# A change to a kernel

A Trainium2 kernel in raw Bass. Each change is traced through the code before it is run; then its result is given, and at the end why.

## The inputs

From the reference program:

~~~python
D_MODEL = 1024
BATCH = 1
SEQ = 1024
DEPTH = 1
DEC_BATCH = 8
DEC_SEQ = 1
PAST_LEN = 4096
PAGE_SIZE = 128
H_A = 4
DK_A = 32
DV_A = 2 * DK_A
W_A = H_A * DV_A
Q_BLOCK = 128
D_LRU = D_MODEL // 2
N_LRU_BLOCKS = 8
LRU_BLOCK = D_LRU // N_LRU_BLOCKS
CONV_W = 4
LRU_C = 8.0
H_C = 4
DH_C = 64
W_C = H_C * DH_C
DIL_PATTERNS = ((128, 1), (512, 4), (2048, 16))
MAX_WINDOW = 2048
D_MIX = W_A + D_LRU + W_C
SPLIT_SIZES = (W_A, W_A, W_A, W_A, D_LRU, D_LRU, W_C, W_C, W_C, W_C)
D_IN = sum(SPLIT_SIZES)
RMS_EPS = 1e-6
kernel_name = "hymba_diffattn_rglru_dilated_step"
_drawn_inputs = setup_inputs
def setup_inputs(seed: int = 0) -> dict:
    key = jax.random.key(seed)
    ks = jax.random.split(key, 26)
    n_pages = PAST_LEN // PAGE_SIZE
    n_used = DEC_BATCH * n_pages
    n_pool = n_used + max(1, n_used // 4)
    w_buf = min(MAX_WINDOW, PAST_LEN)
    page_table = jax.random.permutation(ks[0], n_pool)[:n_used].reshape(DEC_BATCH, n_pages).astype(jnp.int32)
    u = jax.random.uniform(ks[1], (DEPTH, D_LRU), jnp.float32, 0.9, 0.999)
    a0 = u ** (1.0 / LRU_C)
    lru_lambda = jnp.log(a0) - jnp.log1p(-a0)
    return {
        "x_prompt": _normal(ks[2], (BATCH, SEQ, D_MODEL)),
        "x_sample": _normal(ks[3], (DEC_BATCH, DEC_SEQ, D_MODEL)),
        "cache_a_k": _normal(ks[4], (DEPTH, n_pool, PAGE_SIZE, H_A, 2 * DK_A)),
        "cache_a_v": _normal(ks[5], (DEPTH, n_pool, PAGE_SIZE, H_A, DV_A)),
        "state_conv": _normal(ks[6], (DEPTH, DEC_BATCH, CONV_W - 1, D_LRU)),
        "state_lru": _normal(ks[7], (DEPTH, DEC_BATCH, D_LRU), 0.5),
        "cache_c_k": _normal(ks[8], (DEPTH, DEC_BATCH, w_buf, H_C, DH_C)),
        "cache_c_v": _normal(ks[9], (DEPTH, DEC_BATCH, w_buf, H_C, DH_C)),
        "page_table": page_table,
        "ln_pre": 1.0 + _normal(ks[10], (DEPTH, D_MODEL), 0.05),
        "ln_post": 1.0 + _normal(ks[11], (DEPTH, D_MODEL), 0.05),
        "w_in": _normal(ks[12], (DEPTH, D_MODEL, D_IN), D_MODEL ** -0.5),
        "w_out": _normal(ks[13], (DEPTH, D_MIX, D_MODEL), D_MIX ** -0.5),
        "lam_q1": _normal(ks[14], (DEPTH, DK_A), 0.1),
        "lam_k1": _normal(ks[15], (DEPTH, DK_A), 0.1),
        "lam_q2": _normal(ks[16], (DEPTH, DK_A), 0.1),
        "lam_k2": _normal(ks[17], (DEPTH, DK_A), 0.1),
        "subln_g": 1.0 + _normal(ks[18], (DEPTH, DV_A), 0.05),
        "conv_w": _normal(ks[19], (DEPTH, CONV_W, D_LRU), CONV_W ** -0.5),
        "conv_b": _normal(ks[20], (DEPTH, D_LRU), 0.01),
        "w_rgate": _normal(ks[21], (DEPTH, N_LRU_BLOCKS, LRU_BLOCK, LRU_BLOCK), LRU_BLOCK ** -0.5),
        "b_rgate": _normal(ks[22], (DEPTH, D_LRU), 0.01),
        "w_igate": _normal(ks[23], (DEPTH, N_LRU_BLOCKS, LRU_BLOCK, LRU_BLOCK), LRU_BLOCK ** -0.5),
        "b_igate": _normal(ks[24], (DEPTH, D_LRU), 0.01),
        "lru_lambda": lru_lambda,
    }
def setup_inputs(seed=0):
    import zlib
    import numpy as np
    out = dict(_drawn_inputs(seed))
    spreads = {}
    factors = {'lam_q1': 3.442,
     'lam_k1': 8.0,
     'lam_q2': 8.0,
     'lam_k2': 5.517,
     'b_rgate': 22.058,
     'b_igate': 8.0}
    for name, (base, spread) in spreads.items():
        noise = np.random.default_rng([zlib.crc32(name.encode()), seed]).standard_normal(out[name].shape)
        drawn = base * np.exp(spread * noise) if base else spread * noise
        out[name] = __import__('jax').numpy.asarray(drawn.astype(out[name].dtype))
    for name, factor in factors.items():
        out[name] = (out[name] * factor).astype(out[name].dtype)
    return out
~~~

## The kernel

This version passes the check below. Parts that the changes do not touch are left out, as marked.

~~~python
from contextlib import ExitStack
import concourse.bass as bass
from concourse import mybir
P = 128
S = 1024
NB = 8
SW = S + NB
D = 1024
KT = D // P
HA, DKA = 4, 32
HC, DHC = 4, 64
HCA = 2 * HA
W_BR = 256
DL = 512
PAGES, PAGE = 32, 128
QPP = P // PAGES
PPP = PAGE // QPP
CH = 4
NCH = PPP // CH
NK = NB * NCH
SCALE_A, SCALE_C = DKA ** -0.5, DHC ** -0.5
# ... lines 22 to 24 left out
CW = SW // 3
# ... lines 26 to 28 left out
ACT = mybir.ActivationFunctionType
# ... lines 30 to 36 stand in the diff
TI = {n: t for t, n in enumerate(NAMES)}
KEPT = ["qa0", "qa1", "qc0", "qc1", "ka0", "ka1", "kc0", "kc1", "xb0", "xb1", "xb2", "xb3"]
PASSING = [n for n in NAMES if n not in KEPT]
GATES = [n for n in NAMES if n[0] == "g"]
# ... lines 41 to 56 left out
K_AT = {k_step(n): n for n in range(NK)}
# ... lines 58 to 84 stand in the diff
TURNS = [j for j in JOBS if j[1] == "turn"]
assert len(JOB_AT) == len(JOBS)
# ... lines 87 to 93 stand in the diff
YS_AT = {51 + i + i // 4: i for i in range(8)}
assert PSTEPS + 2 * SAMPLE_AT > max(PICK_AT) and SAMPLE_AT + 15 < min(YS_AT)
# ... lines 96 to 107 left out
def build(nc, a, o):
    with ExitStack() as ctx:
        def sem(name):
            return ctx.enter_context(nc.semaphore(name))
        top = [0]
        def at(name, shape, dt=F32):
            size = 4
            for n in shape[1:]:
                size *= n
            size = -(-size // 32) * 32
            t = nc.alloc_sbuf_tensor_at(name, shape, dt, offset=top[0])
            top[0] += size
            return t
# ... lines 121 to 124 left out
        xh, xl = at("xh", [P, KT, SW], F32R), at("xl", [P, KT, SW], F32R)
# ... lines 126 to 132 left out
        PT = [at(f"PT{i}", [P, NQ, P]) for i in range(2)]
        assert top[0] <= x_end
        top[0] = base
        mh, ml = at("mh", [P, KT, SW], F32R), at("ml", [P, KT, SW], F32R)
# ... lines 137 to 145 stand in the diff
        mask_a, mask_c = at("mask_a", [P, S]), at("mask_c", [P, S])
        TMP = [at(f"TMP{i}", [P, SW]) for i in range(4)]
        v_base = top[0]
        top[0] += 2 * 4 * S
        wo = [at("wo0", [P, 2, D], F32R)]
# ... lines 151 to 157 stand in the diff
        sc = [at(f"sc{i}", [P, PPP, HCA]) for i in range(2)]
        ex = [at(f"ex{i}", [P, PPP, HCA]) for i in range(2)]
        qrep = [at(f"qrep{i}", [P, W_BR]) for i in range(2)]
        acc = at("acc", [P, W_BR])
        acc_c = at("acc_c", [P, W_BR])
# ... lines 163 to 170 left out
        lru_x, lru_e = at("lru_x", [P, S]), at("lru_e", [P, S])
# ... lines 172 to 182 left out
        wo.append(at("wo5", [P, 2, D], F32R))
        top[0] = k_base
        wo.append(at("wo6", [P, 2, D], F32R))
        top[0] = s_end
        p_base = top[0]
# ... lines 188 to 195 stand in the diff
        g_pre = at("g_pre", [P, D])
# ... lines 197 to 200 left out
        assert top[0] <= p_end
        top[0] = nat_base
# ... lines 203 to 208 stand in the diff
        x_res = [at(f"x_res{i}", [P, D]) for i in range(2)]
        top[0] = v_base - 4 * SW
        g_post = at("g_post", [P, D])
        top[0] = p_end
        us = at("us", [P, NT, NB])
# ... lines 214 to 227 left out
        ident = at("ident", [P, P])
# ... lines 229 to 234 left out
        pT = at("pT", [P, 4, 8])
# ... lines 236 to 245 left out
        c4 = at("c4", [P, 4])
        nc4 = at("nc4", [P, 4])
        sp = at("sp", [P, 6, 4])
# ... lines 249 to 256 left out
        ps = ctx.enter_context(nc.psum_tensor("ps", [P, 8, 512], F32))
        flat = ps[:].rearrange("p b n -> p (b n)")
        MB, JB, RB, VB = 4, 5, 6, 7
# ... lines 260 to 265 left out
        ck = a["cache_a_k"].rearrange("l n (q r) h d -> (l n q) (r h d)", q=QPP)
# ... lines 267 to 271 left out
        nat_out = {n: t.rearrange("l b (s p) h d -> p (l b s) (h d)", p=P)
# ... lines 273 to 276 left out
        mask_in = sem("mask_in")
# ... lines 278 to 290 stand in the diff
        gate_out = [sem(f"gate_out{i}") for i in range(3)]
# ... lines 292 to 302 left out
        early, early_out = sem("early"), sem("early_out")
        squares = sem("squares")
        roots = sem("roots")
        xn_done = sem("xn_done")
        x_turned = sem("x_turned")
        xh_done, xl_done = sem("xh_done"), sem("xl_done")
        wh_done, wl_done = sem("wh_done"), sem("wl_done")
# ... lines 310 to 315 left out
        k_used = sem("k_used")
# ... lines 317 to 337 left out
        lru_a, lru_om, lru_rt = sem("lru_a"), sem("lru_om"), sem("lru_rt")
        lru_h, lru_mix = sem("lru_h"), sem("lru_mix")
        lru_sq = sem("lru_sq")
        lru_xi, lru_in, lru_last = sem("lru_xi"), sem("lru_in"), sem("lru_last")
        sq_done, nrm_done = sem("sq_done"), sem("nrm_done")
        mix_c = sem("mix_c")
        smix = sem("smix")
        tail_out = sem("tail_out")
        s_conv, ys_part = sem("s_conv"), sem("ys_part")
        sxh_done, sxl_done, ys_out = sem("sxh_done"), sem("sxl_done"), sem("ys_out")
# ... lines 348 to 366 left out
        def passing_free(eng, name):
            i = PASSING.index(name)
            if i >= 3:
                before = PASSING[i - 3]
                if before[0] == "v":
                    eng.wait_ge(job, JOB_NO["turn", before, 1] + 1)
# ... lines 373 to 396 left out
        def stage1_over(eng):
# ... lines 398 to 400 left out
            eng.wait_ge(job_out, len(JOBS))
# ... lines 402 to 411 left out
        def _(sp):
# ... lines 413 to 416 left out
            def load_x(i):
                if i >= 3:
                    sp.wait_ge(xn_done, i - 2)
# ... lines 420 to 423 left out
            def load_w(t):
                if t >= 2:
                    sp.wait_ge(wl_done, t - 1)
# ... lines 427 to 430 left out
            sp.dma_start(ident[:], a["c_ident"]).then_inc(first_in, 16)
# ... lines 432 to 438 left out
                  .then_inc(pages_in, 16)
# ... lines 440 to 446 stand in the diff
                sp.dma_start(qrep[b][:], q_d[0, b].partition_broadcast(P)).then_inc(q_in[b], 16)
# ... lines 448 to 466 left out
            assert n_const[0] == NCONST, n_const
            cs = cn_s[0]
            sp.dma_start(cs[:, 0:2, :], a["state_conv"][0][:, 1:3, :]).then_inc(misc_out, 16)
# ... lines 470 to 475 stand in the diff
                    load_w(t + 2)
                if step == (NT - 2) * KT + 2:
                    sp.wait_ge(wl_done, NT - 1)
                    sp.dma_start(mask_a[:], a["c_mask_a"]).then_inc(mask_in, 16)
                if step == (NT - 1) * KT + 2:
                    sp.wait_ge(wl_done, NT)
                    sp.dma_start(mask_c[:], a["c_mask_c"]).then_inc(late_in, 16)
                ji = JOB_AT.get(step - 1)
                if ji is not None:
# ... lines 485 to 492 stand in the diff
                        n = (("qa", "ka"), ("va", "vc"), ("qc", "kc"), None)[arg]
                        if n is None:
                            sp.dma_start(cs[:, 2, :], r[:]).then_inc(rows_out[1], 16)
                        else:
                            for i, m in enumerate(n):
# ... lines 498 to 500 left out
                                sp.dma_start(dst, r[:, i * W_BR:(i + 1) * W_BR]).then_inc(rows_out[arg % 2], 16)
# ... lines 502 to 510 left out
                    if k == "tail" and arg == 3:
                        sp.wait_ge(job_out, ji + 1)
                        sp.dma_start(cn_p[0, 0], tail).then_inc(tail_out, 16)
                n = K_AT.get(step - 1)
                if n is not None and n % NCH == NCH - 1 and 2 <= n // NCH + 2 < NB:
# ... lines 516 to 522 stand in the diff
                if b is not None:
# ... lines 524 to 527 left out
                b = C_STEP.get(step - 1)
                if b is not None:
                    if b >= 2:
# ... lines 531 to 537 stand in the diff
                                 allow_slow_non_contiguous=True).then_inc(misc_out, 16)
                if kt == 1 and t >= 1 and t - 1 < NT and NAMES[t - 1] in STORED:
                    sp.wait_ge(gated, gate_no(t - 1, 2))
                    i = slot_of(NAMES[t - 1])
                    sp.dma_start(gate_d[GATE_AT[NAMES[t - 1]]], passing[i][:]).then_inc(gate_out[i], 16)
            sp.wait_ge(proj, ALL_CHUNKS)
            def load_wo(k):
                if k < 2:
                    sp.wait_ge(split_done, 16)
# ... lines 547 to 553 stand in the diff
                h, q = UNITS[u] if u < NU else (8, 0)
                if u == UNITS.index((HA, 2)):
                    sp.wait_ge(scored, ITEM_NO["s", UNITS.index((HA, 1)), 0] + 1)
                    sp.wait_ge(split_done, 8)
                    sp.dma_start(v_c[:], nat_out["vc"]).then_inc(vc_nat_in, 16)
# ... lines 559 to 563 left out
                if u in NORM_AT:
# ... lines 565 to 569 left out
                    sp.dma_start(TMP[2][:], gate_d[GATE_AT[f"ga{p}"]]).then_inc(norm_gate_in, 16)
                if u == MIX_C_AT - 4:
                    sp.wait_ge(lru_h, 4)
                    sp.dma_start(TMP[3][:], gate_d[GATE_AT["gc0"]]).then_inc(c_gate_in[0], 16)
                if u - 4 in NORM_AT and NORM_AT[u - 4] == 1:
                    sp.wait_ge(scored, ITEM_NO["norm", 1, 0] + 1)
                    sp.dma_start(TMP[0][:], gate_d[GATE_AT["gc1"]]).then_inc(c_gate_in[1], 16)
            sp.wait_ge(mix_c, 1)
            sp.dma_start(g_post[:], a["ln_post"][0].partition_broadcast(P)).then_inc(gpost_in, 16)
            for f in range(4):
                sp.dma_start(lr_s[0].rearrange("b (f p) -> f p b", p=P)[f], w1[:, 11, NB * f:NB * (f + 1)],
                             allow_slow_non_contiguous=True).then_inc(misc_out, 16)
            sp.wait_ge(ml_done, 6)
            def load_res(i):
# ... lines 584 to 587 left out
                sp.dma_start(x_res[i % 2][0:P if s < NQ else NB, :], src).then_inc(res_in[i % 2], 16)
# ... lines 589 to 604 left out
        def _(pool):
            n_link = [0]
            def link(ins):
                n_link[0] += 1
                ins.then_inc(pool_link, 1)
                pool.wait_ge(pool_link, n_link[0])
            def split_w(t):
                pool.wait_ge(wh_done, t + 1)
                if t >= 2:
                    pool.wait_ge(proj, 3 * (t - 1))
# ... lines 615 to 626 stand in the diff
                b, c = divmod(m, NCH)
                pool.indirect_dma_start(vbuf[m % 3][:].rearrange("p s d -> p (s d)"), None, cv,
                                        bass.IndirectOffsetOnAxis(ap=index[:, b:b + 1], axis=0),
                                        element_offset=c * CH * W_BR).then_inc(v_in[m % 3], 16)
# ... lines 631 to 652 stand in the diff
                    pool.wait_ge(job, JOB_NO["cpv", NB - 1, 0] + 1)
# ... lines 654 to 665 left out
            for step in range(PSTEPS):
                t, kt = divmod(step, KT)
# ... lines 668 to 679 stand in the diff
                    pool.wait_ge(gated, gate_no(TI[g], 2))
                    pool.tensor_tensor(h[:, 0:S], h[:, 0:S], passing[slot_of(g)][:, 0:S], ALU.mult).then_inc(lru_mix, 1)
                if step in SPLIT_AT:
                    split_pair(0, SPLIT_AT.index(step))
            for u in range(NU):
# ... lines 685 to 689 left out
                if u in NORM_AT:
                    p = NORM_AT[u]
                    t = tile_of[f"qa{p}"]
                    pool.wait_ge(core_out, 2 * NQ * (p + 1))
# ... lines 694 to 696 left out
                    pool.tensor_tensor(TMP[0][:, 0:S], t[:, 0:S], t[:, 0:S], ALU.mult).then_inc(sq_done, 1)
# ... lines 698 to 702 left out
                if u == MIX_C_AT:
                    t = tile_of["qc0"]
                    pool.wait_ge(core_out, 6 * NQ)
                    pool.wait_ge(c_gate_in[0], 16)
                    pool.tensor_tensor(t[:, 0:S], t[:, 0:S], TMP[3][:, 0:S], ALU.mult).then_inc(mix_c, 1)
        @block.scalar
        def _(act):
            n_link = [0]
            def link(ins):
                n_link[0] += 1
                ins.then_inc(act_link, 1)
                act.wait_ge(act_link, n_link[0])
            def split_w(t):
# ... lines 716 to 718 left out
                act.activation(wh[t % 2][:], wraw[t % 2][:], ACT.Copy).then_inc(wh_done, 1)
            def x_high(i):
                s = X_ORDER[i]
                w = P if s < NQ else NB
                for h in range(2):
# ... lines 724 to 726 left out
                    act.activation(xh[:, 4 * h:4 * h + 4, s * P:s * P + w], src, ACT.Copy).then_inc(xh_done, 1)
            act.wait_ge(setup_done, 1)
            for i, s in enumerate(X_ORDER):
# ... lines 730 to 736 left out
                act.activation(rstd[0:n, i:i + 1], ss[0:n, i:i + 1], ACT.Sqrt, bias=eps[0:n, 0:1], scale=1.0 / D)\
                    .then_inc(roots, 1)
                if i in (1, 2):
                    split_w(i - 1)
# ... lines 741 to 751 stand in the diff
                d, k = dest(t), kind(t)
                if k != "kept":
# ... lines 754 to 765 stand in the diff
            def job_evac(ji):
                _, k, arg, h = JOBS[ji]
                act.wait_ge(job, ji + 1)
                if k == "param":
                    ins = act.activation(pT[:], ps[:, JB, 0:32].rearrange("p (f n) -> p f n", n=8), ACT.Copy)
# ... lines 771 to 785 left out
                elif k == "gate":
                    w, k0 = h // 2, (h % 2) * 512
                    if arg >= 1 and h == 0:
                        act.wait_ge(lru_in, arg)
                    if arg >= 1 and h == 2:
                        act.wait_ge(lru_h, arg)
                    ins = act.activation((lru_r, lru_x)[w][:, k0:k0 + 512], ps[:, JB, :], ACT.Tanh,
# ... lines 793 to 801 stand in the diff
                    act.wait_ge(acc_zero, 2)
                    if arg >= 1:
                        act.wait_ge(picked_c, arg)
                    for i in range(3):
                        ins = act.activation(acc_c[32 * i:32 * i + HC, :], ps[32 * i:32 * i + HC, JB, 0:W_BR], ACT.Copy)
                ins.then_inc(job_out, 1)
            def sample_events(step):
# ... lines 809 to 821 left out
                if step in PICK_AT:
                    b = PICK_AT[step]
                    act.wait_ge(picked, b + 1)
                    act.activation(res_a[:, b, :], ps[:, RB, 0:24], ACT.Copy).then_inc(res_done, 1)
                b = C_STEP.get(step - 9)
                if b is not None:
# ... lines 828 to 831 left out
                    act.activation(ex_c[b % 2][:], sc_c[b % 2][:], ACT.Exp, scale=SCALE_C).then_inc(exc_done, 1)
                b = C_STEP.get(step - 15)
                if b is not None:
                    act.wait_ge(picked_c, b + 1)
                    act.activation(res_c[:, b, :], ps[:, RB, 32:44], ACT.Copy).then_inc(res_c_done, 1)
            def lru_events(step):
                f = LRU_START.get(step)
                if f is not None:
                    x = tile_of[f"xb{f}"]
                    act.wait_ge(evac, 3 * (TI[f"xb{f}"] + 1))
# ... lines 842 to 868 stand in the diff
                    act.wait_ge(v_used, NCH * (b - 1))
                    act.wait_ge(ds_done, b - 1)
                act.activation(ex[b % 2][:], sc[b % 2][:], ACT.Exp, scale=SCALE_A).then_inc(ex_done, 1)
            for step in range(PSTEPS + 8):
                t, kt = divmod(step, KT)
                if kt == 0:
# ... lines 875 to 878 left out
                    if t == 1:
                        act.wait_ge(s_dve, 1)
                        act.activation(lam2[:], lam2[:], ACT.Exp).then_inc(s_act, 1)
                    if t == 2:
                        act.wait_ge(s_dve, 3)
                        link(act.activation(sp[:, 0, :], pT[:, :, 7], ACT.Abs))
                        act.activation(sp[:, 1, :], sp[:, 0, :], ACT.Exp, scale=-1.0).then_inc(s_act, 1)
# ... lines 886 to 916 left out
            def core_evac(u):
# ... lines 918 to 922 left out
                act.activation(d[r:r + 64, q * P:(q + 1) * P], ps[r:r + 64, RB, 128:256],
                               ACT.Copy).then_inc(core_out, 1)
# ... lines 925 to 930 left out
            def sample_last(i):
                if i == 1:
                    act.wait_ge(s_dve, 5)
                    act.activation(w1[:, 0, :].rearrange("p (b h) -> p b h", h=HC), m_c[:], ACT.Exp, scale=SCALE_C)
                    act.activation(ds_a[:], m_a[:], ACT.Exp, scale=SCALE_A).then_inc(s_act, 1)
                if i == 3:
                    act.wait_ge(s_dve, 6)
                    act.activation(w1[:, 2:4, :], w1[:, 2:4, :], ACT.Tanh, scale=0.5).then_inc(s_act, 1)
                if i == 5:
                    act.wait_ge(s_dve, 7)
                    act.activation(w1[:, 4, :], w1[:, 2, :], ACT.Exp)
                    act.activation(w1[:, 5, :], w1[:, 2, :], ACT.Tanh, scale=-1.0).then_inc(s_act, 1)
                if i == 7:
                    act.wait_ge(s_dve, 8)
                    act.activation(w1[:, 5, :], w1[:, 5, :], ACT.Sqrt).then_inc(s_act, 1)
                if i == 11:
                    act.wait_ge(s_pe, 2)
                    act.activation(w1[:, 9, 0:16], ps[:, VB, 64:80], ACT.Sqrt, bias=eps[:, 0:1]).then_inc(s_act, 1)
# ... lines 949 to 952 left out
            def mix_high(k):
# ... lines 954 to 956 left out
                elif n[1] == "a":
                    act.wait_ge(nrm_done, k + 1)
                else:
                    act.wait_ge(mix_c, k - 5)
                act.activation(mh[:, k, NB:SW], tile_of[n][:, 0:S], ACT.Copy, scale=mix_scale(n)).then_inc(mh_done, 1)
            def split_wo(k):
                if k == 0:
                    gates_stored(act)
                    act.wait_ge(k_used, NK)
                    act.wait_ge(v_used, NK)
# ... lines 967 to 970 left out
                    act.wait_ge(attended, HA * NQ)
# ... lines 972 to 974 left out
                act.activation(wo[k][:, 0, :], wo_raw[k % 2], ACT.Copy).then_inc(woh_done, 1)
            stage1_over(act)
            for u in range(NU + 2):
# ... lines 978 to 989 left out
                if 0 <= u < NU:
# ... lines 991 to 993 left out
                    if YS_AT.get(u - 1) in (3, 7):
# ... lines 995 to 998 left out
                        act.activation(ys_raw[:, i * 512:(i + 1) * 512], ps[0:NB, VB, :], ACT.Copy).then_inc(ys_out, 1)
# ... lines 1000 to 1006 left out
            for s in range(NQ + 1):
# ... lines 1008 to 1016 left out
                act.activation(y_sb[s % 2][0:n, :], src, ACT.Square, accum_out=yss[0:n, s:s + 1]).then_inc(y_sq, 1)
# ... lines 1018 to 1021 left out
        def _(dve):
            n_link = [0]
            def link(ins):
                n_link[0] += 1
                ins.then_inc(dve_link, 1)
                dve.wait_ge(dve_link, n_link[0])
# ... lines 1028 to 1043 left out
            for i, s in enumerate(X_ORDER):
# ... lines 1045 to 1047 left out
                dve.scalar_tensor_tensor(out=xn[i % 2][0:n, :], in0=xraw[i % 3][0:n, :], scalar=rstd[0:n, i:i + 1],
                                         in1=g_pre[0:n, :], op0=ALU.mult, op1=ALU.mult).then_inc(xn_done, 1)
# ... lines 1050 to 1067 left out
            def new_scores(e):
# ... lines 1069 to 1072 left out
                if k_done[0]:
                    dve.wait_ge(k_used, k_done[0])
                link(dve.tensor_tensor(tmp, r[:, 0:W_BR], r[:, W_BR:2 * W_BR], ALU.mult))
                dve.tensor_reduce(snat[:, 8 * e:8 * e + w], tmp.rearrange("p (h d) -> p h d", d=d), AX, ALU.add)\
                   .then_inc(snat_done, 1)
                dve.wait_ge(snat_done, e + 1)
# ... lines 1079 to 1092 stand in the diff
                k_done[0] = n + 1
            def row_max(b):
                dve.wait_ge(sn_in[0], 16)
                dve.wait_ge(k_used, NCH * (b + 1))
                link(dve.tensor_reduce(mx_a[:, b, :], sc[b % 2][:].rearrange("p s h -> p h s"), AX, ALU.max))
                dve.tensor_tensor(mx_a[:, b, :], mx_a[:, b, :], sn_a[:, b, :], ALU.max).then_inc(mx_done, 1)
            def reduce_max(b):
# ... lines 1100 to 1103 left out
                dve.tensor_scalar(dg_a[:], ident[0:HCA, 0:HCA], rm_a[:, 0:1], None, ALU.mult).then_inc(mr_done, 1)
            def reduce_max_c(b):
# ... lines 1106 to 1109 left out
                dve.tensor_scalar(dg_c[:], ident[0:HC, 0:HC], rm_c[:, 0:1], None, ALU.mult).then_inc(mrc_done, 1)
# ... lines 1111 to 1120 left out
            def c_scores(b):
# ... lines 1122 to 1125 left out
                if k_done[0]:
                    dve.wait_ge(k_used, k_done[0])
# ... lines 1128 to 1165 left out
            def lru_events(step):
                f = LRU_START.get(step - 1)
                if f is not None:
                    x = tile_of[f"xb{f}"]
                    dve.wait_ge(conv_first, f + 1)
                    for j in (1, 2):
                        link(dve.scalar_tensor_tensor(out=lru_y[:, j:S], in0=x[:, 0:S - j], scalar=pT[:, f, 3 - j:4 - j],
                                                      in1=lru_y[:, j:S], op0=ALU.mult, op1=ALU.add))
                f = LRU_START.get(step - 3)
                if f is not None:
# ... lines 1176 to 1193 stand in the diff
                    dve.wait_ge(lru_in, f + 1)
                    dve.tensor_tensor_scan(h[:, 0:S], lru_e[:], lru_x[:], 0.0, ALU.mult, ALU.add).then_inc(lru_h, 1)
                    dve.wait_ge(lru_h, f + 1)
                    dve.tensor_scalar(w1[:, 10, f:f + 1], h[:, S - 1:S], 0.5, None, ALU.mult).then_inc(lru_last, 1)
            for step in range(PSTEPS + 8):
                t, kt = divmod(step, KT)
# ... lines 1200 to 1207 left out
                if step == KT - 1:
                    dve.wait_ge(consts_in, 16 * NCONST)
                    link(dve.tensor_tensor(lamp[:], lamv[:, 0:2, :], lamv[:, 2:4, :], ALU.mult))
                    dve.tensor_reduce(lam2[:], lamp[:], AX, ALU.add).then_inc(s_dve, 1)
                if step == 2 * KT - 1:
# ... lines 1213 to 1216 left out
                    dve.tensor_scalar(hb[:], pT[:, :, 5:7], 0.5, None, ALU.mult).then_inc(s_dve, 1)
                    dve.wait_ge(s_act, 2)
                    e, w = sp[:, 1, :], sp[:, 2, :]
                    dve.tensor_scalar(w, e, 1.0, None, ALU.add).then_inc(s_dve, 1)
# ... lines 1221 to 1234 left out
            def mask_scores(u):
                h, q = UNITS[u]
                w = (q + 1) * P
                scale, mask = (SCALE_A, mask_a) if h < HA else (SCALE_C, mask_c)
# ... lines 1239 to 1378 left out
            for k, n in enumerate(MIX):
                if k == 0:
                    dve.wait_ge(attended, NU)
                if k == EARLY_MIX:
                    t = tile_of["qc1"]
                    dve.wait_ge(core_out, NU)
                    dve.wait_ge(c_gate_in[1], 16)
                    dve.tensor_tensor(t[:, 0:S], t[:, 0:S], TMP[0][:, 0:S], ALU.mult).then_inc(mix_c, 1)
                dve.wait_ge(mh_done, k + 1)
                if k == 6:
                    dve.wait_ge(mix_c, 2)
                dve.scalar_tensor_tensor(out=ml[:, k, NB:SW], in0=tile_of[n][:, 0:S], scalar=mix_scale(n),
                                         in1=mh[:, k, NB:SW].bitcast(F32), op0=ALU.mult, op1=ALU.subtract)\
                   .then_inc(ml_done, 1)
            dve.wait_ge(gpost_in, 16)
            for s in range(NQ + 1):
# ... lines 1395 to 1402 left out
                dve.tensor_tensor(y, y, x_res[s % 2][0:n, :], ALU.add).then_inc(y_add, 1)
# ... lines 1404 to 1417 stand in the diff
                pe.wait_ge(xn_done, i + 1)
                for h in range(2):
# ... lines 1420 to 1422 left out
                    for k in range(4):
# ... lines 1424 to 1437 stand in the diff
                    pe.wait_ge(job_out, ji)
                if k == "param":
                    pe.wait_ge(consts_in, 16 * NCONST)
                    for f in range(4):
                        ins = pe.transpose(ps[:, JB, 8 * f:8 * f + 8], prow[:, f * P:(f + 1) * P], ident[0:8, 0:8])
# ... lines 1443 to 1445 left out
                elif k == "rows":
                    pe.wait_ge(evac, 3 * (max(TI[n] for n in ROWS[arg]) + 1))
                    for i, n in enumerate(ROWS[arg]):
                        ins = pe.transpose(ps[0:NB, JB, i * P:(i + 1) * P], us[:, UI[n], :], ident[:])
                elif k == "tail":
                    pe.wait_ge(evac, 3 * (TI[f"xb{arg}"] + 1))
                    ins = pe.transpose(ps[0:3, JB, 0:P], tile_of[f"xb{arg}"][:, S - 3:S], ident[:])
                elif k == "gate":
                    pe.wait_ge(conv_done, arg + 1)
# ... lines 1455 to 1544 left out
            for step in range(PSTEPS):
                t, kt = divmod(step, KT)
# ... lines 1547 to 1588 left out
            def turn(u):
# ... lines 1590 to 1719 left out
~~~

## The check

Each version is built for the chip and then run in the instruction-level simulator with its race detector on. The run must end, and the outputs must be finite and agree with the reference within bounds. A version can fail by a data race, a semaphore race, a deadlock, NaN or inf, wrong values, a read of memory that it has not written, or a refusal by the build. The simulator fills memory that was never written with NaN and refuses most reads of bytes that still belong to an earlier tile.

## Change 1, to the kernel above

~~~diff
--- before.py
+++ after.py
@@ -30,7 +30,7 @@
 AX = mybir.AxisListType.X
 TILES = [("qa0", 0), ("qa1", 128), ("ka0", 256), ("ka1", 384),
          ("xb0", 1024), ("qc0", 2048), ("xb1", 1152), ("gb0", 1536), ("qc1", 2176), ("xb2", 1280), ("gb1", 1664),
-         ("xb3", 1408), ("gb2", 1792), ("kc0", 2304), ("kc1", 2432), ("gb3", 1920),
+         ("xb3", 1408), ("gb2", 1792), ("gb3", 1920), ("kc0", 2304), ("kc1", 2432),
          ("va0", 512), ("va1", 640), ("vc0", 2560), ("vc1", 2688), ("ga0", 768), ("ga1", 896), ("gc0", 2816), ("gc1", 2944)]
 NAMES = [n for n, _ in TILES]
 NT = len(TILES)
@@ -58,27 +58,28 @@
 V_AT = {v_step(m): m for m in range(NK)}
 MAX_AT = {max(k_step(NCH * b + NCH - 1), 36 + b): b for b in range(NB)}
 assert all(v_step(NCH * b) >= s + 11 for s, b in MAX_AT.items())
-MAX_LAGS = {b: (3, 4, 6, 7, 8, 10) if b < NB - 1 else (1, 2, 3, 3, 4, 6) for b in range(NB)}
+MAX_LAGS = {b: (1, 2, 3, 3, 4, 6) if b == NB - 1 else (5, 6, 9, 10, 13, 16) if b else (3, 4, 6, 7, 8, 10) for b in range(NB)}
 TURN_AT, REDUCE_AT, SPREAD_AT, SUB_AT, EXP_AT, SUM_AT = ({s + MAX_LAGS[b][i]: b for s, b in MAX_AT.items()}
                                                         for i in range(6))
 PICK_AT = {v_step(NCH * b + NCH - 1) + 4: b for b in range(NB)}
-C_STEP = {133 + 6 * b: b for b in range(NB)}
+C_STEP = {136 + 11 * b // 2: b for b in range(NB)}
 LRU_START = {42 + 20 * f: f for f in range(4)}
-assert all(s >= KT * (TI[f"xb{f}"] + 1) and s + 27 > KT * (TI[f"gb{f}"] + 1) for s, f in LRU_START.items())
-GATE_JOBS = (5, 7, 9, 11)
+assert all(s >= KT * (TI[f"xb{f}"] + 1) and s + 30 > KT * (TI[f"gb{f}"] + 1) for s, f in LRU_START.items())
+GATE_JOBS = (6, 8, 10, 12)
 JOBS = [(8 * 1 + 2, "param", 0, 0), (8 * 1 + 5, "state", 0, 0)]
 for _r, _ns in ROWS.items():
     JOBS.append((8 * (max(TI[_n] for _n in _ns) + 1) + 1, "rows", _r, 0))
 for _n in ("ka0", "ka1", "va0", "va1", "vc0", "vc1", "kc0", "kc1"):
     for _h in range(2):
-        JOBS.append((8 * (TI[_n] + 1) + 3 + 4 * _h, "turn", _n, _h))
+        _s = 8 * (TI[_n] + 1) + 3 + 3 * _h
+        JOBS.append((_s + (_s - 13 in C_STEP), "turn", _n, _h))
 for _s, _f in LRU_START.items():
     JOBS.append((_s + 2, "tail", _f, 0))
     for _i, _k in enumerate(GATE_JOBS):
         JOBS.append((_s + _k, "gate", _f, _i))
 for _s, _b in C_STEP.items():
     JOBS.append((_s + 13, "cpv", _b, 0))
-SPLIT_AT = [(NT - 2) * KT + 1, (NT - 2) * KT + 4, (NT - 1) * KT + 5, (NT - 1) * KT + 7]
+SPLIT_AT = [(NT - 2) * KT + 1, (NT - 2) * KT + 4, (NT - 1) * KT + 4, (NT - 1) * KT + 6]
 JOBS.sort()
 JOB_NO = {(k, a, h): i for i, (_, k, a, h) in enumerate(JOBS)}
 JOB_AT = {s: i for i, (s, _, _, _) in enumerate(JOBS)}
@@ -87,7 +88,7 @@
 NQ = S // P
 UNITS = [(h, q) for h in range(HA + HC) for q in range(NQ)]
 NU = len(UNITS)
-NORM_AT = {47: 0, 55: 1}
+NORM_AT = {22: 0, 38: 1}
 MIX_C_AT = 52
 SAMPLE_AT = 34
 WO_AT = {41 + k: k for k in range(KT)}
@@ -137,9 +138,9 @@
         w_base = x_end
         top[0] = w_base
         wraw = [at(f"wraw{i}", [P, KT, P]) for i in range(2)]
-        lru_y = at("lru_y", [P, S])
-        wh = [at(f"wh{i}", [P, KT, P], F32R) for i in range(2)]
-        wl = [at(f"wl{i}", [P, KT, P], F32R) for i in range(2)]
+        kbuf_w = at("kbuf2", [P, CH, W_BR])
+        wh_both, wl_both = at("wh", [P, 2, KT, P], F32R), at("wl", [P, 2, KT, P], F32R)
+        wh, wl = [wh_both[:, i] for i in range(2)], [wl_both[:, i] for i in range(2)]
         passing = [at(f"passing{i}", [P, SW]) for i in range(3)]
         w_end = top[0]
         top[0] = w_base
@@ -151,7 +152,7 @@
         w_end = max(w_end, top[0])
         top[0] = w_end
         s_base = top[0]
-        kbuf = [at(f"kbuf{i}", [P, CH, W_BR]) for i in range(2)]
+        kbuf = [at(f"kbuf{i}", [P, CH, W_BR]) for i in range(2)] + [kbuf_w]
         vbuf = [at(f"vbuf{i}", [P, CH, W_BR]) for i in range(3)]
         prod = at("prod", [P, CH, W_BR])
         s_mid = top[0]
@@ -188,8 +189,7 @@
         tile_of = {n: at(n, [P, SW]) for n in KEPT}
         xb_base = p_base + 8 * 4 * SW
         nat_base = top[0]
-        nat = at("nat", [P, NQ, P])
-        lru_r = at("lru_r", [P, S])
+        nat = [at(f"nat{i}", [P, NQ, P]) for i in range(2)]
         p_end = top[0]
         top[0] = xb_base
         xraw = [at(f"xraw{i}", [P, D]) for i in range(3)]
@@ -203,6 +203,7 @@
         wo.append(at("wo7", [P, 2, D], F32R))
         top[0] = p_base + 4 * 4 * SW
         v_c = at("v_c", [P, NQ, W_BR])
+        lru_y, lru_r = tile_of["kc0"][:, 0:S], tile_of["kc1"][:, 0:S]
         wo_raw = [tile_of[f"kc{i}"][:, 0:D] for i in range(2)]
         top[0] = xb_base
         y_sb = [at(f"y_sb{i}", [P, D]) for i in range(2)]
@@ -278,13 +279,13 @@
         late_in = sem("late_in")
         x_in = [sem(f"x_in{i}") for i in range(3)]
         w_landed = [sem(f"w_in{i}") for i in range(2)]
-        k_in = [sem(f"k_in{i}") for i in range(2)]
+        k_in = [sem(f"k_in{i}") for i in range(3)]
         v_in = [sem(f"v_in{i}") for i in range(3)]
         q_in = [sem(f"q_in{i}") for i in range(2)]
         kc_in, qc_in = sem("kc_in"), sem("qc_in")
         vc_in = [sem(f"vc_in{i}") for i in range(2)]
         sn_in = [sem("sn_in0"), sem("sn_in1")]
-        nat_out_done = sem("nat_out")
+        nat_out_done = [sem(f"nat_out{i}") for i in range(2)]
         rows_out = [sem(f"rows_out{i}") for i in range(2)]
         snat_out = sem("snat_out")
         q_out = sem("q_out")
@@ -440,7 +441,7 @@
             sp.dma_start(quarter[:], a["c_quarter"]).then_inc(pages_in, 16)
             for i in range(3, NQ + 1):
                 load_x(i)
-            sp.wait_ge(early_out, 2)
+            sp.wait_ge(early_out, 1)
             sp.dma_start(q_d[0], rows[1][:, 0:W_BR]).then_inc(q_out, 16)
             sp.wait_ge(q_out, 16)
             for b in range(2):
@@ -470,6 +471,7 @@
             def load_kc(b):
                 for i, r in enumerate(C_ROWS):
                     sp.dma_start(kc[:, i, :], cck[b, r, :]).then_inc(kc_in, 16)
+            turn_no = [0]
             for step in range(PSTEPS + 8):
                 t, kt = divmod(step, KT)
                 if kt == 0 and 1 <= t and t + 2 < NT:
@@ -485,8 +487,10 @@
                     _, k, arg, h = JOBS[ji]
                     if k == "turn" and h == 1:
                         sp.wait_ge(job_out, ji + 1)
+                        i = turn_no[0] % 2
                         f = int(arg[2]) * P
-                        sp.dma_start(nat_out[arg[:2]][:, :, f:f + P], nat[:]).then_inc(nat_out_done, 16)
+                        sp.dma_start(nat_out[arg[:2]][:, :, f:f + P], nat[i][:]).then_inc(nat_out_done[i], 16)
+                        turn_no[0] += 1
                     if k == "rows":
                         sp.wait_ge(job_out, ji + 1)
                         r = rows[arg % 2]
@@ -516,7 +520,7 @@
                     b = n // NCH + 2
                     sp.wait_ge(k_used, n + 1)
                     sp.dma_start(qrep[b % 2][:], q_d[0, b].partition_broadcast(P)).then_inc(q_in[b % 2], 16)
-                if step == min(C_STEP) - 7:
+                if step == min(C_STEP) - 5:
                     sp.wait_ge(lru_h, 4)
                     load_kc(0)
                 b = C_STEP.get(step + 5)
@@ -531,7 +535,7 @@
                         sp.wait_ge(job, JOB_NO["cpv", b - 2, 0] + 1)
                     for i, r in enumerate(C_ROWS):
                         sp.dma_start(vc[b % 2][:, i, :], ccv[b, r, :]).then_inc(vc_in[b % 2], 16)
-                f = LRU_START.get(step - 24)
+                f = LRU_START.get(step - 28)
                 if f is not None:
                     sp.wait_ge(lru_last, f + 1)
                     sp.dma_start(lr_p[0, 0, f * P:(f + 1) * P].unsqueeze(1), w1[:, 10, f:f + 1],
@@ -547,7 +551,8 @@
                 else:
                     sp.wait_ge(wol_done, k - 1)
                 sp.dma_start(wo_raw[k % 2], w_out[k]).then_inc(wo_in[k % 2], 16)
-            sp.wait_ge(nat_out_done, 16 * 8)
+            for j in range(2):
+                sp.wait_ge(nat_out_done[j], 16 * 4)
             sp.dma_start(v_a[:], nat_out["va"]).then_inc(va_in, 16)
             gates_stored(sp)
             for u in range(NU + 1):
@@ -615,12 +620,12 @@
                 pool.tensor_tensor(wl[t % 2][:], wraw[t % 2][:], wh[t % 2][:].bitcast(F32), ALU.subtract)\
                     .then_inc(wl_done, 1)
             def load_k(n):
-                if n >= 2:
-                    pool.wait_ge(k_used, n - 1)
+                if n >= 3:
+                    pool.wait_ge(k_used, n - 2)
                 b, c = divmod(n, NCH)
-                pool.indirect_dma_start(kbuf[n % 2][:].rearrange("p s d -> p (s d)"), None, ck,
+                pool.indirect_dma_start(kbuf[n % 3][:].rearrange("p s d -> p (s d)"), None, ck,
                                         bass.IndirectOffsetOnAxis(ap=index[:, b:b + 1], axis=0),
-                                        element_offset=c * CH * W_BR).then_inc(k_in[n % 2], 16)
+                                        element_offset=c * CH * W_BR).then_inc(k_in[n % 3], 16)
             def load_v(m):
                 if m >= 3:
                     pool.wait_ge(v_used, m - 2)
@@ -631,22 +636,23 @@
             def sample_events(step):
                 n = K_AT.get(step - 1)
                 if n is not None:
-                    if n + 2 < NK:
-                        load_k(n + 2)
+                    if n + 3 < NK:
+                        load_k(n + 3)
                 m = V_AT.get(step - 1)
                 if m is not None and m + 3 < NK:
                     load_v(m + 3)
             split_w(0)
             split_w(1)
             pool.wait_ge(index_done, 1)
-            for n in range(2):
+            pool.wait_ge(xn_done, 6)
+            for n in range(3):
                 load_k(n)
             for m in range(3):
                 load_v(m)
             def split_pair(p, i):
                 if p == 0 and i == 0:
-                    pool.wait_ge(nat_out_done, 16 * 8)
-                    pool.wait_ge(lru_in, 4)
+                    for j in range(2):
+                        pool.wait_ge(nat_out_done[j], 16 * 4)
                     pool.wait_ge(evac, 3 * (TI["kc1"] + 1))
                 if p == 0 and i == 2:
                     pool.wait_ge(kc_used, NB)
@@ -668,12 +674,12 @@
                 if kt == 0 and 1 <= t and t + 1 < NT:
                     split_w(t + 1)
                 sample_events(step)
-                f = LRU_START.get(step - 20)
+                f = LRU_START.get(step - 23)
                 if f is not None:
                     pool.wait_ge(lru_rt, f + 1)
                     pool.wait_ge(lru_xi, f + 1)
-                    pool.tensor_tensor(lru_x[:], lru_x[:], lru_r[:], ALU.mult).then_inc(lru_in, 1)
-                f = LRU_START.get(step - 27)
+                    pool.tensor_tensor(lru_x[:], lru_x[:], lru_r, ALU.mult).then_inc(lru_in, 1)
+                f = LRU_START.get(step - 30)
                 if f is not None:
                     h, g = tile_of[f"xb{f}"], f"gb{f}"
                     pool.wait_ge(lru_last, f + 1)
@@ -741,11 +747,7 @@
                 if i >= 1:
                     x_high(i - 1)
                 if i == 5:
-                    act.wait_ge(early, 2)
-                    act.activation(us[:, 0:2, :], ps[:, JB, 0:16].rearrange("p (t b) -> p t b", b=NB), ACT.Copy)\
-                       .then_inc(early_out, 1)
-                if i == 6:
-                    act.wait_ge(early, 3)
+                    act.wait_ge(early, 1)
                     act.activation(rows[1][:, 0:W_BR], ps[0:NB, JB, 0:W_BR], ACT.Copy).then_inc(early_out, 1)
             x_high(NQ)
             def evacuate(t):
@@ -754,12 +756,16 @@
                     passing_free(act, NAMES[t])
                 if t in (TI["xb0"], TI["xb1"], TI["xb2"], TI["xb3"]) or (t < 2):
                     act.wait_ge(xl_done, 18)
+                if NAMES[t] == "kc0":
+                    act.wait_ge(lru_om, 4)
+                if NAMES[t] == "kc1":
+                    act.wait_ge(lru_in, 4)
                 for c in range(3):
                     act.wait_ge(proj, 3 * t + c + 1)
                     src = ps[:, bank_of(t, c), 0:CW]
                     ins = act.activation(d[:, c * CW:(c + 1) * CW], src, ACT.Tanh if k == "gate" else ACT.Copy,
                                          scale=0.5 if k == "gate" else 1.0)
-                    if c == 2 and k != "gate" and t >= 2:
+                    if c == 2 and k != "gate":
                         ins = act.activation(us[:, UI[NAMES[t]], :], src[:, CW - NB:CW], ACT.Copy)
                     ins.then_inc(evac, 1)
             turn_no = [0]
@@ -793,9 +799,9 @@
                                          bias=hb[:, arg, w:w + 1], scale=0.5)
                 elif k == "turn":
                     i = turn_no[0] // 2
-                    if i >= 1:
-                        act.wait_ge(nat_out_done, 16 * i)
-                    ins = act.activation(nat[:, 4 * h:4 * h + 4, :],
+                    if i >= 2:
+                        act.wait_ge(nat_out_done[i % 2], 16 * (i // 2))
+                    ins = act.activation(nat[i % 2][:, 4 * h:4 * h + 4, :],
                                          ps[:, JB, :].rearrange("p (k n) -> p k n", n=P), ACT.Copy)
                     turn_no[0] += 1
                 elif k == "cpv":
@@ -842,27 +848,27 @@
                     act.wait_ge(job_out, JOB_NO["param", 0, 0] + 1)
                     if f >= 1:
                         act.wait_ge(lru_om, f)
-                    act.activation(lru_y[:], x[:, 0:S], ACT.Identity, bias=pT[:, f, 4:5], scale=pT[:, f, 3:4])\
+                    act.activation(lru_y, x[:, 0:S], ACT.Identity, bias=pT[:, f, 4:5], scale=pT[:, f, 3:4])\
                        .then_inc(conv_first, 1)
-                f = LRU_START.get(step - 8)
+                f = LRU_START.get(step - 10)
                 if f is not None:
                     act.wait_ge(job_out, JOB_NO["gate", f, 1] + 1)
                     if f >= 1:
                         act.wait_ge(lru_h, f)
-                    act.activation(lru_e[:], lru_r[:], ACT.Exp, bias=c4[:, f:f + 1], scale=c4[:, f:f + 1]).then_inc(lru_a, 1)
-                f = LRU_START.get(step - 10)
+                    act.activation(lru_e[:], lru_r, ACT.Exp, bias=c4[:, f:f + 1], scale=c4[:, f:f + 1]).then_inc(lru_a, 1)
+                f = LRU_START.get(step - 13)
                 if f is not None:
                     act.wait_ge(lru_a, 2 * f + 1)
-                    act.activation(lru_r[:], lru_r[:], ACT.Tanh, bias=nc4[:, f:f + 1], scale=nc4[:, f:f + 1])\
+                    act.activation(lru_r, lru_r, ACT.Tanh, bias=nc4[:, f:f + 1], scale=nc4[:, f:f + 1])\
                        .then_inc(lru_a, 1)
-                f = LRU_START.get(step - 14)
+                f = LRU_START.get(step - 16)
                 if f is not None:
                     act.wait_ge(lru_xi, f + 1)
-                    act.activation(lru_y[:], lru_e[:], ACT.Square).then_inc(lru_sq, 1)
-                f = LRU_START.get(step - 18)
+                    act.activation(lru_y, lru_e[:], ACT.Square).then_inc(lru_sq, 1)
+                f = LRU_START.get(step - 20)
                 if f is not None:
                     act.wait_ge(lru_om, f + 1)
-                    act.activation(lru_r[:], lru_r[:], ACT.Sqrt).then_inc(lru_rt, 1)
+                    act.activation(lru_r, lru_r, ACT.Sqrt).then_inc(lru_rt, 1)
             def exp_a(b):
                 act.wait_ge(sub_done, b + 1)
                 if b >= 2:
@@ -1079,14 +1085,14 @@
             k_done = [0]
             def k_chunk(n):
                 b, c = divmod(n, NCH)
-                dve.wait_ge(k_in[n % 2], 16 * (n // 2 + 1))
+                dve.wait_ge(k_in[n % 3], 16 * (n // 3 + 1))
                 if c == 0:
                     dve.wait_ge(q_in[b % 2], 16 * (b // 2 + 1))
                 if n >= 1:
                     dve.wait_ge(k_used, n)
                 if c == 0 and b >= 2:
                     dve.wait_ge(ex_done, b - 1)
-                link(dve.tensor_tensor(prod[:], kbuf[n % 2][:], qrep[b % 2][:].unsqueeze(1).to_broadcast([P, CH, W_BR]),
+                link(dve.tensor_tensor(prod[:], kbuf[n % 3][:], qrep[b % 2][:].unsqueeze(1).to_broadcast([P, CH, W_BR]),
                                        ALU.mult))
                 dve.tensor_reduce(sc[b % 2][:, CH * c:CH * (c + 1), :],
                                   prod[:].rearrange("p s (h d) -> p s h d", d=DKA), AX, ALU.add).then_inc(k_used, 1)
@@ -1176,18 +1182,18 @@
                     x = tile_of[f"xb{f}"]
                     dve.scalar_tensor_tensor(out=lru_y[:, 3:S], in0=x[:, 0:S - 3], scalar=pT[:, f, 0:1], in1=lru_y[:, 3:S],
                                              op0=ALU.mult, op1=ALU.add).then_inc(conv_done, 1)
-                f = LRU_START.get(step - 13)
+                f = LRU_START.get(step - 14)
                 if f is not None:
                     dve.wait_ge(job_out, JOB_NO["gate", f, 3] + 1)
-                    dve.scalar_tensor_tensor(out=lru_x[:], in0=lru_x[:], scalar=1.0, in1=lru_y[:], op0=ALU.add, op1=ALU.mult)\
+                    dve.scalar_tensor_tensor(out=lru_x[:], in0=lru_x[:], scalar=1.0, in1=lru_y, op0=ALU.add, op1=ALU.mult)\
                        .then_inc(lru_xi, 1)
-                f = LRU_START.get(step - 16)
+                f = LRU_START.get(step - 18)
                 if f is not None:
                     dve.wait_ge(lru_a, 2 * f + 2)
                     dve.wait_ge(lru_sq, f + 1)
-                    dve.scalar_tensor_tensor(out=lru_r[:], in0=lru_y[:], scalar=1.0, in1=lru_r[:], op0=ALU.add, op1=ALU.mult)\
+                    dve.scalar_tensor_tensor(out=lru_r, in0=lru_y, scalar=1.0, in1=lru_r, op0=ALU.add, op1=ALU.mult)\
                        .then_inc(lru_om, 1)
-                f = LRU_START.get(step - 22)
+                f = LRU_START.get(step - 26)
                 if f is not None:
                     h = tile_of[f"xb{f}"]
                     dve.wait_ge(job, JOB_NO["tail", f, 0] + 1)
@@ -1404,14 +1410,14 @@
         @block.tensor
         def _(pe):
             pe.wait_ge(first_in, 32)
-            def early_q(t):
-                pe.wait_ge(wl_done, t + 1)
+            def early_q():
+                pe.wait_ge(wl_done, 2)
                 pe.wait_ge(xl_done, 2)
-                out = ps[:, JB, NB * t:NB * (t + 1)]
+                out = ps[0:NB, JB, 0:W_BR]
                 for kt in range(KT):
-                    pe.matmul(out, wh[t][:, kt, :], xh[:, kt, S:SW], start=(kt == 0), stop=False)
-                    pe.matmul(out, wh[t][:, kt, :], xl[:, kt, S:SW], start=False, stop=False)
-                    ins = pe.matmul(out, wl[t][:, kt, :], xh[:, kt, S:SW], start=False, stop=(kt == KT - 1))
+                    pe.matmul(out, xh[:, kt, S:SW], wh_both[:, :, kt, :], start=(kt == 0), stop=False)
+                    pe.matmul(out, xl[:, kt, S:SW], wh_both[:, :, kt, :], start=False, stop=False)
+                    ins = pe.matmul(out, xh[:, kt, S:SW], wl_both[:, :, kt, :], start=False, stop=(kt == KT - 1))
                 ins.then_inc(early, 1)
             for i, s in enumerate(X_ORDER):
                 n = P if s < NQ else NB
@@ -1424,14 +1430,9 @@
                         f = (4 * h + k) * P
                         ins = pe.transpose(ps[:, u % 5, k * n:(k + 1) * n], xn[i % 2][0:n, f:f + P], ident[0:n, 0:n])
                     ins.then_inc(x_turned, 1)
-                if i in (2, 4):
-                    early_q(i // 2 - 1)
-                if i == 6:
-                    pe.wait_ge(early_out, 1)
-                    for t in range(2):
-                        ins = pe.transpose(ps[0:NB, JB, t * P:(t + 1) * P], us[:, t, :], ident[:])
-                    ins.then_inc(early, 1)
-            pe.wait_ge(early_out, 2)
+                if i == 4:
+                    early_q()
+            pe.wait_ge(early_out, 1)
             def job_pe(ji):
                 _, k, arg, h = JOBS[ji]
                 if ji >= 1:
~~~

### Trace

1. Diff inventory:
   - `TILES`: `gb3` moves ahead of `kc0`, `kc1`.
   - Schedule: `MAX_LAGS`, `C_STEP`, the LRU assert, `GATE_JOBS`, turn jobs, `SPLIT_AT`, `NORM_AT`.
   - SBUF: `kbuf2` takes the place of `lru_y`; `wh`/`wl` become halves of two joint tensors; `nat` gets a second buffer in place of `lru_r`; `lru_y`, `lru_r` become views of `kc0`, `kc1`.
   - Semaphores: three `k_in`, two `nat_out_done`.
   - SP: `early_out` at 1, `turn_no`, `load_kc(0)`, the `lr_p` step, final nat waits.
   - Pool: `load_k` three deep, an `xn_done` wait, `split_pair` waits, LRU steps.
   - ACT: one early copy, two waits in `evacuate`, `us` also for t<2, `nat[i % 2]`, LRU steps.
   - DVE: `k_in[n % 3]`, LRU steps. PE: one `early_q` with swapped operands.

2. Tile numbers. `xb0..xb3` are 4, 6, 9, 11; `gb0..gb3` are 7, 10, 12, 13; `kc0`=14, `kc1`=15, `va0`=16, `vc1`=19; NT=24. LRU starts 42, 62, 82, 102 meet 40, 56, 80, 96, and s+30 gives 72, 92, 112, 132 against 64, 88, 104, 112. Both assert halves hold. `PASSING` keeps its order because `kc` is not in it.

3. Are job steps unique? Turns: 27,30; 35,38; 123,126; 131,134; 139,142; 147,150; 155,158; 163,166. `C_STEP` is 136,141,147,152,158,163,169,174, so cpv falls at 149,154,160,165,171,176,182,187. No turn is shifted. Rows, by the names that the SP branch prints, are 33, 161, 129 (and 97 for the xb group). Tails are 44,64,84,104; gates 48–54, 68–74, 88–94, 108–114; param and state 10, 13. No step repeats, so `len(JOB_AT) == len(JOBS)` holds.

4. Do the new homes of `lru_y` and `lru_r` clash with the real `kc` tiles? `kc0` is evacuated by ACT around step 120 and `kc1` around 128. The last `lru_y` read is DVE's `lru_om` for f=3, and ACT waits `lru_om` 4. The last `lru_r` read is Pool's product, and ACT waits `lru_in` 4. PE's convolution reads precede gate job 3, which DVE waits on before `lru_xi`, which ACT's Square waits on. Ordered by those two waits.

5. Can those waits cycle? `lru_om` 4 is issued by DVE at 120 and needs ACT's Tanh at 115 and Square at 118, both before ACT's stop. `lru_in` 4 is Pool at 125 and needs ACT's Sqrt at 122 and DVE's `lru_xi` at 116. DVE's K chunks need Pool loads issued three chunks ahead, before Pool can stall. No cycle is visible.

6. LRU middle trip, f=1, s=62. Gate 1 is PE at 70, the Exp on ACT at 72. Gate 3 is 74, DVE `lru_xi` 76, Square 78, `lru_om` 80, Sqrt 82, Pool 85, scan 88, store 90, mix 92. At 82 ACT also starts f=2 and waits `lru_om` 2, from DVE step 80. Gate 0 of f=2 waits `lru_in` 2, from Pool 85, and is PE job 88. Each producer comes at an earlier step than its consumer.

7. K ring. Prologue loads 0,1,2; `load_k(3)` waits `k_used` 1 and fills slot 0, whose chunk 0 has been reduced. Middle: n=30 waits 28, slot 0, held by 27. Last: n=63 waits 61, slot 0, held by chunk 60. DVE waits `k_in[0]` at 16·22 for n=63. One load is in flight per semaphore, which the Trainium skill's DMA page asks for. `NK`=64 loads are issued, none twice.

8. Space of `kbuf2`: 4·256·4 = 4096 bytes, exactly the old `lru_y`. In the later layout it lies under `TMP[0]` (w_base+8192). Pool's first printed write there is in the norm at u=22, after `core_out` 16. `row_max(7)` waits `k_used` 64 within DVE's stage 1. The printed writers of `TMP[0]` come after stage 1.

9. Two `nat` buffers: 2·4096 equals old `nat` plus `lru_r`, so `p_end` is unchanged. Pair i writes `nat[i % 2]` after `nat_out_done[i % 2]` ≥ 16·(i//2): pair 2 waits 16, pair 7 waits 48. SP counts only h==1, giving the same slot. Four stores per semaphore make 64, matching `16 * 4`. `nat1` may share bytes with the early x buffers, yet its first write is at step 35, after ACT waited `xl_done` 18 in `evacuate`.

10. Early q. `xh[:, kt, S:SW]` is a 128×8 stationary operand, `wh_both[:, :, kt, :]` a moving one of 2·128=256 columns, and the output is 8 partitions × 256 fp32 = 1 KiB in bank `JB`. The product x·w gives rows directly, column t·128+j, as `rows[1][:, 0:W_BR]` had. The TensorE page permits 512 moving columns. `wl_done` 2 covers both halves; bank 5 is outside `u % 5`. The three-dimensional moving pattern against a flat output has equal counts; whether the builder minds is not printed.

11. Counts: `early` reaches 1 and ACT waits 1; `early_out` reaches 1, and SP and PE wait 1. `us[:, 0:2]`, formerly written by the early path, is now written by `evacuate` for t=0,1, before the rows job waits on `evac`. The bytes read have a writer.

12. Does `xn_done` 6 block Pool into a cycle? `split_w(0)` and `split_w(1)` come first, so PE's `wl_done` 2 is met; ACT's root for i=5 precedes its `early` wait. The printed Pool code feeds nothing else to the x loop.

13. `MAX_LAGS` for b=1..6 puts Exp at s+13 and sum at s+16, while the assert only guarantees `v_step` ≥ s+11. Would the V consumer be placed ahead of an Exp that ACT cannot reach? Subtract sits at s+10. `k_step` and `v_step` are left out, so the margin cannot be formed. b=0 and b=7 keep the short lags, and a separate tuple for them fits middle values with more room. This stays open, without evidence of failure.

14. `NORM_AT` 22 and 38 need `core_out` 16 and 32, from units 0–15 and 0–31, so they can be met. SP loads `gc1` into `TMP[0]` at u=42 after item norm 1; `gc0` uses `TMP[3]` at u=48. Overlap with the omitted sample work cannot be tested.

15. C cadence and splits. `load_kc(0)` at 131 waits `lru_h` 4 (step 128). cpv b waits `picked_c` b. Splits at 177, 180, 188, 190 follow the last nat store near 167 and the last C start 174. Closed.

16. Forecast: the riskiest new access is `kc0`/`kc1` serving as LRU scratch, closed by `act.wait_ge(lru_om, 4)` and `act.wait_ge(lru_in, 4)`. The residual risks are the stretched max lags (deadlock) and the early norm. A pass is expected.

Verdict before the run: it passes the check (chance of passing: 71 in 100).

### Result

The version failed with a semaphore race.

~~~text
SemaphoreRace: DVE (I-4491) increments semaphore 212:mix_c from 1 to 2 and is not ordered after SP (I-465)'s wait for it >= 1, which can be met by Pool (I-1172) (incremented it to 1) and also by this update: on hardware the wait may pass after either.
~~~

## Trying a fix

DVE's `mix_c` increment for `qc1` can overtake Pool's for `qc0`, so SP's `sp.wait_ge(mix_c, 1)`, meant for Pool's, may pass on DVE's. `g_post`, which SP then loads, starts where `TMP[3]` does, the gate that Pool's product reads. With `NORM_AT` 55, Pool's norm 1 followed its product at u=52. SP loaded `gc1` at u=59 after `scored` for norm 1, and DVE waited `c_gate_in[1]`, which likely carried the order. The changed `NORM_AT` puts norm 1 at 38 and this load at 42, before 52, so `core_out` and `c_gate_in[1]` no longer imply Pool's increment. One repair is to order DVE's increment after Pool's. A DVE wait does this also for ACT's `act.wait_ge(mix_c, k - 5)`, and keeps the early norms.

~~~diff
--- before.py
+++ after.py
@@ -1390,4 +1390,5 @@
                     dve.wait_ge(core_out, NU)
                     dve.wait_ge(c_gate_in[1], 16)
+                    dve.wait_ge(mix_c, 1)
                     dve.tensor_tensor(t[:, 0:S], t[:, 0:S], TMP[0][:, 0:S], ALU.mult).then_inc(mix_c, 1)
                 dve.wait_ge(mh_done, k + 1)
~~~

Pool is then the only possible source of the first `mix_c` increment, and DVE's second follows it, so the waits at 1 in SP and ACT are sound. The total stays 2. Pool's product needs `core_out` 48 and `c_gate_in[0]`, and no printed producer of these needs DVE's tail, so a deadlock is unlikely. The remaining risk is another order that the old norm positions gave to left-out lines, or a hidden fault in the other schedule changes. Chance of passing: 82 in 100.

The patched version passed the check.

The run confirms that ordering DVE's increment after Pool's removes the race and that the added wait does not deadlock; the patched version was not run on a chip. It cures the fault: the first `mix_c` count can come only from Pool. It gives up an overlap, since DVE's `qc1` product, and not just its increment, now waits for Pool's `qc0` product. The early norms stay. The old order through `scored` rests on left-out lines, as the try's "likely" says.

## Why change 1 failed

For a wait for at least a count, an increment that it did not count is safe if ordered after the wait, or after the increments that the wait counted. The message names the first; the second suffices here. Before the change Pool's queue order gave it, together with left-out lines from that square to `scored`: norm 1's square came behind the `qc0` product.

A chip could be harmed if Pool lagged (not run): SP could overwrite the `gc0` gate that Pool still has to read, and ACT's k=6 copy could read `qc0` unmultiplied. The first follows from the message and the printed code. The second also takes `qc0` to be the k=6 entry of `MIX`, whose definition is left out.

The trace in hindsight. Step 14 stopped short. It checked that "`core_out` 16 and 32" can be met and where `gc0` and `gc1` land, but not what the old order of norm 1 after `MIX_C_AT` had guaranteed. `MIX_C_AT` is printed just below `NORM_AT`.

Listing the users of `mix_c` would have shown it: increments on two engines, and waits for 1 on SP and ACT. Following DVE's increment back through its waits leads to SP's wait on `ITEM_NO["norm", 1, 0] + 1`, and so to the very item that the change moved. DVE's `core_out` wait for `NU` does not bring Pool's product with it; the patched version's wait does.

Step 16 then named the LRU scratch, the max lags and the early norm in general terms, with no semaphore race among them.

To carry over. When a change moves an event across another on one engine's queue, list every semaphore with increments from two engines. For each wait, check that a chain in the new order still puts every increment that it did not count after the wait or after the increments that it counted.
